# A change to a kernel

A Trainium2 kernel in Tile. Each change is traced through the code before it is run; then its result is given, and at the end why.

## The inputs

From the reference program:

~~~python
D_MODEL = 2048
BATCH = 1
SEQ = 256
DEPTH = 2
CHUNK = 64
Q_BLOCK = 128
N_A = DEPTH // 2
N_B = DEPTH - N_A
RWKV_HEAD = 64
RWKV_HEADS = D_MODEL // RWKV_HEAD
DECAY_LORA = max(32, int(round(1.8 * D_MODEL ** 0.5 / 32)) * 32)
AAA_LORA = max(32, int(round(1.8 * D_MODEL ** 0.5 / 32)) * 32)
GN_EPS = 64e-5
DIFF_HEADS = D_MODEL // 256
DIFF_HEAD_DIM = D_MODEL // DIFF_HEADS // 2
SUBLN_EPS = 1e-5
DEEPNORM_ALPHA = (2.0 * DEPTH) ** 0.25
DEEPNORM_BETA = (8.0 * DEPTH) ** -0.25
LN_EPS = 1e-5
DEPTH_2 = 1
NSA_HEADS = 8
NSA_KV_GROUPS = 2
NSA_HG = NSA_HEADS // NSA_KV_GROUPS
NSA_DK = 128
NSA_WIDTH = NSA_HEADS * NSA_DK
KV_W = NSA_KV_GROUPS * NSA_DK
CMP_BLOCK = 32
CMP_STRIDE = 16
SEL_BLOCK = 64
SEL_TOPN = 16
WINDOW = 512
FORCE = 1e4
NEG = -1e30
RET_HEADS = 4
RET_DK = 256
RET_DV = 256
RET_WIDTH = RET_HEADS * RET_DV
RET_CHUNK = 128
ROPE_BASE = 10000.0
GN_EPS_2 = 1e-6
MIX_WIDTH = NSA_WIDTH + RET_WIDTH
T5_BUCKETS = 32
T5_MAX_DIST = 128
D_FF = 4 * D_MODEL
def setup_inputs(seed=0):
    out = dict(first_inputs(seed))
    for name, value in second_inputs(seed + 1).items():
        if name != "x":
            out[name + "_2"] = value
    return out
def setup_inputs(seed=0):
    import zlib
    import numpy as np
    out = dict(_drawn_inputs(seed))
    spreads = {}
    factors = {'a_mu_lora': 3.639,
     'a_w1': 8.0,
     'a_w2': 8.0,
     'a_k_k': 5.708,
     'a_k_a': 3.93,
     'a_gn_g': 4.117,
     'a_gn_b': 8.0,
     'b_lambda': 8.0,
     'b_subln_g': 5.415,
     'cmp_pe_k_2': 8.0,
     'cmp_b1_k_2': 51.568,
     'cmp_b1_v_2': 8.0}
    for name, (base, spread) in spreads.items():
        noise = np.random.default_rng([zlib.crc32(name.encode()), seed]).standard_normal(out[name].shape)
        drawn = base * np.exp(spread * noise) if base else spread * noise
        out[name] = __import__('jax').numpy.asarray(drawn.astype(out[name].dtype))
    for name, factor in factors.items():
        out[name] = (out[name] * factor).astype(out[name].dtype)
    return out
~~~

## The kernel

This version passes the check below. Parts that the changes do not touch are left out, as marked.

~~~python
import math
from contextlib import ExitStack
import numpy as np
import concourse.bass as bass
import concourse.tile as tile
from concourse import mybir
F32 = mybir.dt.float32
FR = mybir.dt.float32r
AF = mybir.ActivationFunctionType
OP = mybir.AluOpType
AX = mybir.AxisListType.X
PS = bass.MemoryType.PSUM
DRAM = bass.MemoryType.DRAM
D = 2048
# ... lines 15 to 27 left out
def const_tables():
    c = {}
    p = np.arange(128)
    c["ident"] = np.eye(128, dtype=np.float32)
# ... lines 32 to 80 left out
def body(tc, I, out, dbg=None, stop=99):
    nc = tc.nc
    V, S, G, PE = nc.vector, nc.scalar, nc.gpsimd, nc.tensor
    dbg = dbg or {}
    with ExitStack() as ctx:
# ... lines 86 to 94 left out
        def mbank(*dims):
            t = pm.tile([128, 512], F32, tag="m", name="m")
            if dims:
                n = int(np.prod(dims))
                names = "abcd"[:len(dims)]
                return t[:, :n].rearrange(
                    f"p ({' '.join(names)}) -> p {' '.join(names)}", **{k: v for k, v in zip(names, dims)})
            return t
        def dump(name, src):
            if name in dbg:
                G.dma_start(dbg[name], src)
# ... lines 106 to 110 left out
        def load(pool, name, src, shape, eng=None, **kw):
            t = pool.tile(shape, F32, tag=name, name=name, **kw)
            (eng or S).dma_start(t, src)
            return t
        def bc_rows(src, n):
            return bass.AP(tensor=src.tensor, offset=src.offset, ap=[[0, 128], [1, n]])
# ... lines 117 to 121 left out
        S.copy(warm, mhalf)
        lnc = cst.tile([128, 15, KT], F32, name="lnc")
        def rpow(dst, src, n):
            G.tensor_tensor(dst, src, mhalf.to_broadcast([128, n]), op=OP.pow)
        def transpose(dst, src, n=128):
            PE.transpose(dst, src, ident[:n, :n])
# ... lines 128 to 134 left out
        def split_from(hlx, g, ks, ts, src):
            h, l = hlx.h[g][:, ks, ts], hlx.l[g][:, ks, ts]
            S.copy(h, src)
            V.tensor_sub(l, src, h.bitcast(F32))
        def tok_to_hl(hlx, g, src, tts=(0, 1)):
            if hlx.h[g] is None:
                hlx.alloc(g)
            for tt in tts:
                p = mbank(4, 128)
                for i in range(4):
                    transpose(p[:, i], src[:, tt, 128 * i:128 * i + 128])
                split_from(hlx, g, slice(0, 4), slice(128 * tt, 128 * tt + 128), p)
        soon, side = [], []
        raw0 = []
        def pop():
            q = soon or side
            if q:
                q.pop(0)()
        def stepped(steps):
            def go():
                if next(steps, "end") is None:
                    side.insert(0, go)
# ... lines 157 to 165 left out
        def flush():
            while soon or side:
                pop()
        def dense(hlx, w, n=512, ks=None, hook=None):
            acc = [pa.tile([128, 512], F32, tag="acc", name="acc") for _ in range(2)]
            ks = ks or list(range(KT))
            for q in range(0, len(ks), 2):
# ... lines 173 to 178 left out
                for i in range(2):
                    wh = hl.tile([128, 512], FR, tag="wh", name="wh")[:, :n]
                    wl = hl.tile([128, 512], FR, tag="wl", name="wl")[:, :n]
                    S.copy(wh, r[:, i])
# ... lines 183 to 186 left out
                    for tt in range(2):
# ... lines 188 to 190 left out
                        PE.matmul(o, a, wh, start=first, stop=False)
                        PE.matmul(o, a, wl, start=False, stop=False)
                        PE.matmul(o, b, wh, start=False, stop=last)
# ... lines 194 to 197 left out
        def norm_between(hlo, w, evac, finish, hlx, src, gain, offset, w_next, wp):
            def tr(g, tt):
                def go(acc):
                    if hlx.h[g] is None:
                        hlx.alloc(g)
                    p = mbank(4, 128)
                    y = wp.tile([128, 4, 128], F32, tag="y", name="y", bufs=3)
                    for i in range(4):
                        transpose(p[:, i], src[:, tt, 512 * g + 128 * i:512 * g + 128 * i + 128])
                    for i in range(4):
# ... lines 208 to 210 left out
                        else:
                            S.activation(y[:, i], p[:, i], AF.Identity, scale=gain[:, c], bias=offset[:, c])
                    split_from(hlx, g, slice(0, 4), slice(128 * tt, 128 * tt + 128), y)
                return go
            def first(acc):
                evac(0, 3, acc[0])
                finish(0)
# ... lines 218 to 224 left out
            finish(1)
# ... lines 226 to 228 left out
        def residual_ln(res_block, dst):
# ... lines 230 to 234 left out
            def finish(tt):
# ... lines 236 to 243 left out
            return evac, finish
        def gain_rows(dst, gain, offset, after=None):
            for j in range(4):
                for tt in range(2):
                    def piece(j=j, tt=tt):
                        d = dst[:, tt, 512 * j:512 * j + 512]
                        E = (G, V)[j % 2]
                        E.tensor_mul(d, d, gain[j])
                        E.tensor_add(d, d, offset[j])
                        if after:
                            after(tt, j)
                    side.append(piece)
        def rows_of(tiles, src, eng=None, w=D):
            n = D // len(tiles)
            for i, t in enumerate(tiles):
                for a in range(0, n, w):
                    b = min(w, n - a)
                    (eng or G).dma_start(t[:, a:a + b], bc_rows(src[n * i + a:n * i + a + b], b))
# ... lines 262 to 267 left out
        def lag_block(hlx, w, store, hooks, place=0):
# ... lines 269 to 271 left out
            def products(tt, k):
# ... lines 273 to 276 left out
                PE.matmul(acc[tt], a, wh, start=k == 0, stop=False)
                PE.matmul(acc[tt], a, wl, start=False, stop=False)
                PE.matmul(acc[tt], b, wh, start=False, stop=k == KT - 1)
            for step in range(KT + lag):
# ... lines 281 to 283 left out
                if step < KT:
# ... lines 285 to 294 left out
                    S.copy(wh, raw[:, step % 2])
# ... lines 296 to 307 left out
        with ExitStack() as actx:
# ... lines 309 to 327 left out
            ident = const("ident", eng=G)
# ... lines 329 to 348 left out
            def mixed(which, ahead=8):
                hx = HL()
                def pair(q):
# ... lines 352 to 356 left out
                    S.copy(h, ms)
# ... lines 358 to 391 left out
            def r_block(j, hook=None):
                acc = dense(hx, I["w_r"][j], hook=hook)
                rT = ap1.tile([128, 4, T], F32, tag="E", name="rT")
                def turn(tt, e):
                    p = mbank(4, 128)
# ... lines 397 to 402 left out
                for tt in range(2):
                    e = ap2.tile([128, 512], F32, tag="k0", name="ev")
                    S.copy(e, acc[tt])
# ... lines 406 to 409 left out
            pt = [mbank(256), mbank(256)]
# ... lines 411 to 416 left out
            def low_rank(q, li):
# ... lines 418 to 420 left out
                tc.keep_in_program_order(S.copy(wp[:, 0], w1))
# ... lines 422 to 425 left out
                S.copy(mh, ms)
                V.tensor_sub(ml, ms, mh.bitcast(F32))
                for i in range(2):
                    for n, (a, b) in enumerate(((0, mh), (0, ml), (1, mh))):
                        PE.matmul(pt[li], wp[:, a, i], b[:, i], start=q + i + n == 0, stop=q == 7 and i + n == 3)
            def low_rank_end():
                S.activation(hw[:96], pt[0][:96], AF.Tanh)
                S.copy(ha, pt[1][:96])
# ... lines 434 to 438 left out
            for q in range(8):
                for li in range(2):
                    side.append(lambda q=q, li=li: low_rank(q, li))
                    side.append(lambda: None)
            side.append(low_rank_end)
# ... lines 444 to 466 left out
            def k_block(j):
# ... lines 468 to 472 left out
                def turn(tt, w, src, dst, cp):
                    p = mbank(4, 128)
                    for i in range(4):
                        transpose(p[:, i], src[:, 128 * i:128 * i + 128])
# ... lines 477 to 480 left out
                for tt in range(2):
# ... lines 482 to 485 left out
                    S.copy(k1, acc[tt])
# ... lines 487 to 489 left out
                    V.reduce_sum(ss, sq, axis=AX)
# ... lines 491 to 493 left out
                    soon.append(lambda tt=tt, k1=k1: turn(tt, 1, k1, kT, S.copy))
# ... lines 495 to 500 left out
            def v_block(j, hook):
                acc = dense(hx, I["w_v"][j], hook=hook)
                for tt in range(2):
                    S.copy(vo[:, tt, 512 * j:512 * j + 512], acc[tt])
# ... lines 505 to 509 left out
            S.copy(tri, trif)
# ... lines 511 to 516 left out
            def wkv_prepare(gi, W):
# ... lines 518 to 523 left out
                zp = mbank(2, 256)
                for tt in range(2):
                    PE.matmul(zp[:, tt], hw[:, 128 * tt:128 * tt + 128], w2[:, 0], start=True, stop=True)
# ... lines 527 to 531 left out
                S.copy(sh, sig)
# ... lines 533 to 537 left out
                for ct in range(2):
                    ep = mbank(2, 2, 128)
                    for tt in range(2):
                        for i, part in enumerate((sh, sl)):
                            PE.matmul(ep[:, tt], part[:, tt, 128 * ct:128 * ct + 128], tri, start=i == 0, stop=i == 1)
# ... lines 543 to 547 left out
                zp = mbank(2, 256)
                tha = ap1.tile([128, 2, 256], F32, tag="tha", name="tha")
                f = ap1.tile([128, 2, 256], F32, tag="f", name="f")
                for ct in range(2):
                    PE.matmul(zp[:, ct], w2[:96, 1, 128 * ct:128 * ct + 128], ha, start=True, stop=True)
                for ct in range(2):
                    c = c0 + ct
                    S.activation(tha[:, ct], zp[:, ct], AF.Tanh, bias=a0h[:, c:c + 1], scale=0.5)
# ... lines 556 to 579 left out
                for ct in range(2):
                    ps = [mbank(4, 128) for _ in range(2)]
                    for ci in range(4):
                        tt, eo = divmod(ci, 2)
                        for h in range(2):
                            hb = slice(64 * h, 64 * h + 64)
                            PE.matmul(ps[h][:, ci], KB[hb, ct, tt, 2 * eo:2 * eo + 2],
# ... lines 587 to 591 left out
                bp = mbank(T)
                for ct in range(2):
                    PE.matmul(bp[32 * ct:32 * ct + 2], rkm[:, 2 * gi + ct], rj[:, ct], start=True, stop=True)
                for ct in range(2):
                    S.copy(bonT[32 * ct:32 * ct + 2], bp[32 * ct:32 * ct + 2])
# ... lines 597 to 619 left out
            def wkv_products(gi, W, KB, ZR, AT, ATe, PC, d2):
                KBt = ap2.tile([128, 2, 4, 128], F32, tag="KBt", name="KBt")
                for ct in range(2):
                    p = mbank(4, 128)
                    for i in range(4):
                        transpose(p[:, i], KB[:, ct, i // 2, 2 * (i % 2):2 * (i % 2) + 2])
                    S.copy(KBt[:, ct], p)
                yield 0.9
                Zt = ap1.tile([128, 2, 2, 128], F32, tag="Zt", name="Zt")
                p = mbank(2, 2, 128)
                for ct in range(2):
                    for tt in range(2):
                        for eo in range(2):
                            PE.matmul(p[64 * (1 - eo):64 * (1 - eo) + 64, ct, tt], ZR[:, ct, tt, 1 + eo], ident,
                                      start=True, stop=True)
                S.copy(Zt, p)
                bp = mbank(2, 64)
# ... lines 637 to 654 left out
            def wkv_run(gi, W, AT, ATe, ZR, KBt, PC, bon, xd, Zt):
                cols = slice(256 * gi, 256 * gi + 256)
                X, XT = xd[:, 0], xd[:, 1]
                Bs = [slice(64, 128), slice(0, 64)]
                Ks = [slice(0, 64), slice(64, 128)]
                def mm8(lhs, rhs):
                    p = mbank(8, 64)
                    for m in range(8):
                        for eo in range(2):
                            B = Bs[eo]
                            PE.matmul(p[B, m], lhs(m, eo, B), rhs(m, eo, B), start=True, stop=True)
# ... lines 666 to 683 left out
                S.copy(VU[0:64, :, 0], vg[0:64])
                S.copy(VU[64:128, :, 1], vg[64:128])
# ... lines 686 to 688 left out
                S.copy(AV, p)
                yield 1.1
                ps = [mbank(2, 2, 64) for _ in range(2)]
                for ct in range(2):
                    for tt in range(2):
                        for eo, h in ((0, 0), (1, 1), (0, 1), (1, 0)):
                            hb = slice(64 * h, 64 * h + 64)
                            PE.matmul(ps[eo][hb, ct, tt], Zt[Bs[eo], ct, tt, hb], XT2[Bs[eo], 4 * ct + 2 * h + tt],
# ... lines 697 to 701 left out
                for eo in range(2):
                    S.copy(VU[Bs[eo], :, eo], p[Bs[eo]].rearrange("p (a t) n -> p t a n", t=2))
# ... lines 704 to 707 left out
                for ci in range(4):
                    tt, eo = divmod(ci, 2)
                    B, K = Bs[eo], Ks[eo]
                    if ci in (1, 2):
                        zs = [mbank(2, 2, 64) for _ in range(2)]
                    if ci:
                        for ct in range(2):
                            for h in range(2):
                                hb = slice(64 * h, 64 * h + 64)
                                PE.matmul(zs[h][:, eo, ct], ZR[hb, ct, tt, 2 * eo:2 * eo + 2], St[hb, ct],
# ... lines 718 to 721 left out
                    if ci < 3:
                        sp = mbank(2, 64)
                        for ct in range(2):
                            for h in range(2):
                                hb = slice(64 * h, 64 * h + 64)
                                PE.matmul(sp[hb, ct], KBt[:, ct, ci, hb], VU[:, tt, eo, 2 * ct + h],
                                          start=True, stop=True)
                        Sn = ap2.tile([128, 2, 64], F32, tag="St", name="St")
                        src = sp
                        if ci:
                            V.tensor_add(Sn, sp, St)
                            src = Sn
                        V.tensor_mul(Sn, src, PC[:, :, ci:ci + 1].to_broadcast([128, 2, 64]))
                        St = Sn
                    if eo:
                        for ch in range(4):
                            for e in range(2):
                                PE.matmul(zs[ch % 2][Ks[e], e, ch // 2], AT[:, ch, 2 * tt + e, rc[e]],
                                          VU[:, tt, e, ch], start=False, stop=True, skip_group_check=True)
                        for h in range(2):
                            for e in range(2):
                                S.copy(yb[Ks[e], tt, h::2], zs[h][Ks[e], e])
                    yield 1.1
                W["f", gi] = dict(yb=yb, st=st, bon=bon, vg=vg)
            def wkv_finish(gi, yb, st, bon, vg):
# ... lines 747 to 750 left out
                V.reduce_sum(st[:, 0], y8, axis=AX)
                V.tensor_scalar(st[:, 0], st[:, 0], -1.0 / 64, None, op0=OP.mult)
                for i in range(8):
                    S.activation(sq[:, i], y8[:, i], AF.Square, bias=st[:, 0, i:i + 1], accum_out=st[:, 1, i:i + 1])
# ... lines 755 to 786 left out
            def finish(gi):
# ... lines 788 to 805 left out
            def program():
                while soon or side:
# ... lines 808 to 810 left out
                for gi in range(8):
# ... lines 812 to 816 left out
                    if gi:
                        gs.append((finish(gi - 1), 0.1, *SP[2]))
                    yield from merge(*gs)
                yield from finish(7)
# ... lines 821 to 882 left out
        def block_T(dst, acc, wp, scale=None):
            def turn(tt, e):
                p = mbank(4, 128)
# ... lines 886 to 888 left out
            for tt in range(2):
                e = wp.tile([128, 512], F32, tag="ev", name="ev")
                if scale is None:
                    S.copy(e, acc[tt])
# ... lines 893 to 898 left out
        with ExitStack() as bctx:
            b1 = bctx.enter_context(tc.tile_pool(name="b1", bufs=1))
            b2 = bctx.enter_context(tc.tile_pool(name="b2", bufs=2))
# ... lines 902 to 906 left out
            V.reduce_sum(lm[:, 0:2], lv[:, :, 0], axis=AX)
# ... lines 908 to 915 left out
            early = b1.tile([128, 2, D], F32, tag="ob", name="early")
            gain_rows(x1, rows_of([early[:, 0]], I["ln_g0"]), rows_of([early[:, 1]], I["ln_b0"]))
# ... lines 918 to 921 left out
            for j in range(4):
                acc = dense(hx1, I["w_vb"][j])
                for tt in range(2):
                    S.copy(vt[:, tt, 512 * j:512 * j + 512], acc[tt])
# ... lines 926 to 928 left out
            def diff_head(h, qT):
                bias = b2.tile([128, 384], F32, tag="bias", name="bias")
                G.tensor_scalar(bias, dist, -(2.0 ** -(h + 1)), None, op0=OP.mult)
                ss = sm.tile([128, 2], F32, tag="bss", name="bss")
                sbs, aTs, ops = [], [], []
                for tt in range(2):
                    nk = 128 * (tt + 1)
                    p = mbank(2, nk)
                    for m in range(2):
                        PE.matmul(p[:, m], qT[:, 2 * (h % 2) + m, 128 * tt:128 * tt + 128], kT[:, 2 * h + m, :nk],
                                  start=True, stop=True)
                    sb = b2.tile([128, 2, 256], F32, tag="sb", name="sb", bufs=4)[:, :, :nk]
                    V.scalar_tensor_tensor(sb, p, scale,
                                           bias[:, None, 128 * tt:128 * tt + nk].to_broadcast([128, 2, nk]),
# ... lines 943 to 945 left out
                    V.reduce_max(mx[:, 0:2], sb, axis=AX)
                    V.tensor_scalar(mx[:, 0:2], mx[:, 0:2], -1.0, None, op0=OP.mult)
                    for m in range(2):
                        S.activation(sb[:, m], sb[:, m], AF.Exp, bias=mx[:, m:m + 1], accum_out=sums[:, m:m + 1])
# ... lines 950 to 956 left out
                for tt in range(2):
                    pT = mbank(2, 128)
# ... lines 959 to 964 left out
                for tt in range(2):
                    o = mbank(256)
                    for k in range(tt + 1):
                        PE.matmul(o, aTs[tt][:, k], vt[:, k, 256 * h:256 * h + 256], start=k == 0, stop=k == tt)
                    oe = b2.tile([128, 256], F32, tag="oe", name="oe")
                    junk = b2.tile([128, 256], F32, tag="junk", name="junk")
                    S.copy(oe, o)
# ... lines 972 to 978 left out
            for j in range(4):
# ... lines 980 to 982 left out
                for h in (2 * j, 2 * j + 1):
                    heads.append(diff_head(h, qT))
                side.append(stepped(in_turn(heads)))
            hob = HL()
            for j in range(4):
                acc = dense(hx1, I["w_qg"][4 + j])
                flush()
                for tt in range(2):
                    silu_gate(ob[:, tt, 512 * j:512 * j + 512], acc[tt], b2)
                hob.alloc(j, yp_)
                soon.append(lambda j=j: tok_to_hl(hob, j, ob[:, :, 512 * j:512 * j + 512]))
            flush()
            dump("kb", kT)
            dump("ob", ob)
        def rms_stats(parts, n=2):
            r = sm.tile([128, n], F32, tag=f"rms{n}", name="rms")
            V.reduce_sum(r, parts, axis=AX)
            V.tensor_scalar(r, r, 1.0 / D, RMS_EPS, op0=OP.mult, op1=OP.add)
            rpow(r, r, n)
            return r
        def square_part(src, tt, j, parts, wp):
            junk = wp.tile([128, 512], F32, tag="ev", name="jk")
            S.activation(junk, src[:, tt, 512 * j:512 * j + 512], AF.Square, accum_out=parts[:, tt, j:j + 1])
        ssC = cst.tile([128, 3, 2, 4], F32, name="ssC")
        with tc.tile_pool(name="lnb", bufs=2) as wp:
            gm = wp.tile([128, 8, KT], F32, tag="gm", name="gm", bufs=1)
            for i in range(2):
                V.tensor_mul(gm[:, i], lnc[:, 2 + i], lnc[:, 4])
            acc_c = norm_between(hob, I["w_ob"], *residual_ln(
                lambda tt, j: x1[:, tt, 512 * j:512 * j + 512], x2), hx2, x2, gm[:, 0], gm[:, 1], I["w_in0"][2], wp)
        if stop_here(3):
            return
        hm = HL()
        hx3 = HL()
        with ExitStack() as cctx:
            c1 = cctx.enter_context(tc.tile_pool(name="c1", bufs=1))
            c2 = cctx.enter_context(tc.tile_pool(name="c2", bufs=2))
            cd = cctx.enter_context(tc.tile_pool(name="cd", bufs=1, space=DRAM))
            wg = c1.tile([128, 4, KT, 32], F32, tag="rt1", name="wg")[:, 0]
            G.dma_start(wg, I["w_gate"])
            few = c1.tile([128, 128], F32, name="few")
            t5t, v31, cb1 = few[:33, 0:8], few[:, 8:9], few[:, 10:12]
            peT = few[:, 16:80].rearrange("p (v l) -> p v l", v=2)
            kcT = few[:, 80:112].rearrange("p (g n) -> p g n", g=2)
            G.dma_start(t5t, I["t5"])
            oneh = load(c1, "oneh", I["onehot"], [33, 384], G)
            t5s = c1.tile([8, 384], F32, name="t5s")
            t5d = cd.tile([8, 384], F32, name="t5d")
            T5 = c1.tile([128, 8, 256], F32, name="T5")
            t5r = cd.tile([128, 8, 384], F32, name="t5r")
            def t5_table():
                p = mbank(384)
                PE.matmul(p[:8], t5t, oneh, start=True, stop=True)
                V.tensor_copy(t5s, p[:8])
                G.dma_start(t5d, t5s)
                G.dma_start(t5r, bass.AP(tensor=t5d.tensor, offset=t5d.offset, ap=[[0, 128], [384, 8], [1, 384]]))
                G.dma_start(T5, bass.AP(tensor=t5r.tensor, offset=t5r.offset + 127,
                                        ap=[[8 * 384 - 1, 128], [384, 8], [1, 256]]))
            G.dma_start(v31, I["consts"][:, _OFF["v31"][0]:_OFF["v31"][0] + 1])
            cos, sin = const("cos", c1, G), const("sin", c1, G)
            ret = const("ret", c1, G)
            G.dma_start(peT, I["pe"])
            G.dma_start(cb1, I["cmp_b1"])
            cw2 = load(c1, "cw2", I["cmp_w2"], [128, 2, 128], G)
            early = [c1.tile([128, 2, 1024], F32, tag=n_, name="early") for n_ in ("vr", "orr")]
            cT = early[1][:, 0].rearrange("p (a n) -> p a n", a=4)
            cAB = early[0][:, 0].rearrange("p (v g n) -> p v g n", v=2, g=2)
            cw1 = early[0][:, 1].rearrange("p (b l n) -> p b l n", b=2, l=4)
            rs2 = cst.tile([128, 2], F32, name="rs2")
            rs2h = cst.tile([128, 2], F32, name="rs2h")
            places = [yp_.tile([128, 1024], F32, tag=f"x{n_}{i}", name="early") for n_ in "hl" for i in range(2)]
            gain_rows(x2, rows_of(places[:2], I["ln_g1"], nc.sync, 512), rows_of(places[2:], I["ln_b1"], nc.sync, 512),
                      lambda tt, j: square_part(x2, tt, j, ssC[:, 0], c2))
            acc_q = dense(hx2, I["w_in0"][0])
            flush()
            dump("x2", x2)
            V.tensor_copy(rs2, rms_stats(ssC[:, 0]))
            V.tensor_scalar(rs2h, rs2, 0.5, None, op0=OP.mult)
            qaT = c1.tile([128, 8, T], F32, name="qaT")
            kcat = c1.tile([128, 2, 2, T], F32, name="kcat")
# ... lines 1063 to 1070 stand in the diff
                    if i == 0:
                        for ver in range(2):
                            V.tensor_add(cAB[:, ver].rearrange("p g (n l) -> p g n l", l=16),
                                         cT[:, 2 * kv:2 * kv + 2].rearrange("p g (n l) -> p g n l", l=16),
                                         peT[:, kv, None, None, 16 * ver:16 * ver + 16].to_broadcast([128, 2, 16, 16]))
                        fetch(0)
                        fetch(1)
                        return
# ... lines 1079 to 1091 stand in the diff
                    S.activation(z[:, 1], z[:, 1], AF.Tanh, scale=math.sqrt(2.0 / math.pi))
                    V.tensor_scalar(z[:, 1], z[:, 1], 0.5, 0.5, op0=OP.mult, op1=OP.add)
                    V.tensor_mul(z[:, 2], z[:, 0], z[:, 1])
                def finish():
                    if kv == 0:
                        p = mbank(2, 15)
                        PE.matmul(p, cw2[:, 0], z[:, 2], start=True, stop=True)
                        V.tensor_copy(kcT[:, :, :15], p)
                    else:
                        p = mbank(2, 128)
# ... lines 1102 to 1108 stand in the diff
                whl = c1.tile([128, 2 * KT, 2, 32], FR, tag="rt0", name="whl")[:, :KT]
                S.copy(whl[:, :, 0], wg)
                V.tensor_sub(whl[:, :, 1], wg, whl[:, :, 0].bitcast(F32))
                p = mbank(256)
                for k in range(KT):
                    g, kk = divmod(k, 4)
                    PE.matmul(p[:64], whl[:, k], hx2.h[g][:, kk], start=k == 0, stop=k == KT - 1,
                              skip_group_check=True)
                    PE.matmul(p[:32], whl[:, k, 0], hx2.l[g][:, kk], start=False, stop=k == KT - 1,
                              skip_group_check=True)
                S.copy(gT, p[:64])
            def gate_finish():
                for tt in range(2):
                    p = mbank(64)
                    transpose(p, gT[:, 128 * tt:128 * tt + 128], 64)
                    V.tensor_copy(gates[:, tt], p[:, 0:24])
                    V.tensor_add(gates[:, tt], gates[:, tt], p[:, 32:56])
                    S.activation(gates[:, tt], gates[:, tt], AF.Tanh, scale=rs2h[:, tt:tt + 1])
                V.tensor_scalar(gates, gates, 0.5, 0.5, op0=OP.mult, op1=OP.add)
            ck, cv = compress(0), compress(1)
            side += [gate_products, ck[0], gate_finish] + ck[1:9] + [t5_table, ck[9]] + cv[:2] + [ck[10]] + cv[2:]
            for j in range(2):
                block_T(qaT[:, 4 * j:4 * j + 4], dense(hx2, I["w_in0"][1]) if j else acc_q, c2, rs2)
            for i in range(2):
                acc = dense(hx2, I["w_in0"][3 + i])
                for tt in range(2):
                    e = c2.tile([128, 512], F32, tag="ev", name="ev")
                    S.activation(e[:, :256], acc[tt][:, :256], AF.Copy, scale=rs2[:, tt:tt + 1])
                    S.activation(vcat[:, i, tt], acc[tt][:, 256:], AF.Copy, scale=rs2[:, tt:tt + 1])
                    def turn_k(i=i, tt=tt, e=e):
                        p = mbank(2, 128)
                        for g in range(2):
                            transpose(p[:, g], e[:, 128 * g:128 * g + 128])
                        V.tensor_copy(kcat[:, :, i, 128 * tt:128 * tt + 128], p)
                    soon.append(turn_k)
            def nsa_head(h):
                g = h // 4
                scores, turned = [], []
                for tt in range(2):
                    nk, nc_ = 128 * (tt + 1), (7, 15)[tt]
                    p, pc = mbank(2, nk), mbank(16)
                    q = qaT[:, h, 128 * tt:128 * tt + 128]
                    PE.matmul(p, q, kcat[:, g, :, :nk], start=True, stop=True)
                    PE.matmul(pc[:, :nc_], q, kcT[:, g, :nc_], start=True, stop=True)
                    sb = c2.tile([128, 2, 256], F32, tag="sb", name="sb")[:, :, :nk]
                    sc = c2.tile([128, 16], F32, tag="sc", name="sc")[:, :nc_]
                    V.scalar_tensor_tensor(sb, p, scale, T5[:, h, None, 256 - nk:256].to_broadcast([128, 2, nk]),
                                           op0=OP.mult, op1=OP.add)
                    V.scalar_tensor_tensor(sc, pc[:, :nc_], scale, T5[:, h, (159, 31)[tt]::16],
                                           op0=OP.mult, op1=OP.add)
                    mx = sm.tile([128, 3], F32, tag="cmx", name="cmx")
                    sums = sm.tile([128, 3], F32, tag="csums", name="csums")
                    V.reduce_max(mx[:, 1:3], sb, axis=AX)
                    V.reduce_max(mx[:, 0:1], sc, axis=AX)
                    V.tensor_scalar(mx, mx, -1.0, None, op0=OP.mult)
                    for i, t in enumerate((sc, sb[:, 0], sb[:, 1])):
                        S.activation(t, t, AF.Exp, bias=mx[:, i:i + 1], accum_out=sums[:, i:i + 1])
                    V.reciprocal(sums, sums)
                    V.tensor_mul(sums, sums, gates[:, tt, 3 * h:3 * h + 3])
                    if tt == 0:
                        V.tensor_mul(sums[:, 0:1], sums[:, 0:1], v31)
                    for i, t in enumerate((sc, sb[:, 0], sb[:, 1])):
                        V.tensor_scalar(t, t, sums[:, i:i + 1], None, op0=OP.mult)
                    scores.append((sb, sc))
                yield
                for tt in range(2):
                    nc_ = (7, 15)[tt]
                    sb, sc = scores[tt]
                    pT, pcT = mbank(4, 128), mbank(128)
                    n = 2 * (tt + 1)
                    for i in range(2):
                        for k in range(tt + 1):
                            transpose(pT[:, i * (tt + 1) + k], sb[:, i, 128 * k:128 * k + 128])
                    transpose(pcT[:nc_], sc)
                    aT = c2.tile([128, 4, 128], F32, tag="aT", name="aT")
                    acT = c2.tile([16, 128], F32, tag="acT", name="acT")
                    S.copy(aT[:, :n], pT[:, :n])
                    V.tensor_copy(acT[:nc_], pcT[:nc_])
                    turned.append((aT, acT))
                yield
                oT = mbank(256)
                for tt in range(2):
                    nc_ = (7, 15)[tt]
                    aT, acT = turned[tt]
                    o = oT[:, 128 * tt:128 * tt + 128]
                    for i in range(2):
                        for k in range(tt + 1):
                            PE.matmul(o, vcat[:, i, k, 128 * g:128 * g + 128], aT[:, i * (tt + 1) + k],
                                      start=i + k == 0, stop=False)
                    PE.matmul(o, vc[:nc_, g], acT[:nc_], start=False, stop=True)
                if h % 4 == 0:
                    hm.alloc(h // 4, yp_)
                split_from(hm, h // 4, h % 4, slice(0, T), oT)
            rT_ = {}
            for which in range(2):
                rt = c1.tile([128, 8, T], F32, tag=f"rt{which}", name="rt")
                rT_[which] = rt
                for j in range(2):
                    side.append(stepped(nsa_head(2 * which + j)))
                    acc = dense(hx2, I["w_in1"][2 * which + j])
                    for tt in range(2):
                        e = c2.tile([128, 512], F32, tag="ev", name="ev")
                        S.activation(e, acc[tt], AF.Copy, scale=rs2[:, tt:tt + 1])
                        a, b = (c2.tile([128, 4, 128], F32, tag=g_, name="ro") for g_ in ("th", "gz"))
# ... lines 1213 to 1217 left out
                        def turn_r(rt=rt, j=j, tt=tt, a=a):
                            p = mbank(4, 128)
# ... lines 1220 to 1225 left out
            def ret_head(h):
                p = mbank(384)
                for d in range(2):
                    PE.matmul(p[:, :256], rT_[1][:, 2 * h + d, :128], rT_[0][:, 2 * h + d], start=d == 0, stop=d == 1)
                for d in range(2):
                    PE.matmul(p[:, 256:], rT_[1][:, 2 * h + d, 128:], rT_[0][:, 2 * h + d, 128:],
# ... lines 1232 to 1236 left out
                o = mbank(2, 256)
                PE.matmul(o[:, 0], it[:, :128], vh[:, 0], start=True, stop=True)
                PE.matmul(o[:, 1], it[:, 128:256], vh[:, 0], start=True, stop=False)
                PE.matmul(o[:, 1], it[:, 256:], vh[:, 1], start=False, stop=True)
# ... lines 1241 to 1251 left out
            for j in range(2):
                side.append(stepped(nsa_head(4 + j)))
# ... lines 1254 to 1256 left out
                for h in (2 * j, 2 * j + 1):
                    side.append(stepped(ret_head(h)))
            for j in range(2):
                side.append(stepped(nsa_head(6 + j)))
# ... lines 1261 to 1270 left out
            if "mixT" in dbg:
                for gq in range(2):
                    for lo, t in ((0, hm.h[gq]), ):
# ... lines 1274 to 1298 left out
        with ExitStack() as mctx:
# ... lines 1300 to 1315 left out
            def evac_down(qd, tt, j, acc):
                sl = slice(512 * j, 512 * j + 512)
                d = dn[:, tt, sl]
                if qd == 0:
                    S.copy(d, acc)
# ... lines 1321 to 1405 left out
~~~

## The check

Each version is built for the chip and then run in the instruction-level simulator with its race detector on. The run must end, and the outputs must be finite and agree with the reference within bounds. A version can fail by a data race, a semaphore race, a deadlock, NaN or inf, wrong values, a read of memory that it has not written, or a refusal by the build. The simulator fills memory that was never written with NaN and refuses most reads of bytes that still belong to an earlier tile. Tile gives a tile its slot at its first write; tiles of one tag take their slots in the order in which the code first writes them, while other ready work may be reordered; a deadlock over slots is found when the kernel is built.

## Change 1, to the kernel above

~~~diff
--- before.py
+++ after.py
@@ -1063,8 +1063,12 @@
             vcat = c1.tile([128, 2, 2, 256], F32, name="vcat")
             block_T(cT, acc_c, c2, rs2)
             vc = c1.tile([16, 2, 128], F32, name="vc")
+            fold = early[1][:, 1, 512:544]
+            V.reduce_sum(fold, ident.rearrange("p (j r) -> p r j", j=4), axis=AX)
             def compress(kv):
-                hp = mbank(2, 15)
+                hp = mbank(128)
+                hs = early[1][:, 1, 256 + 128 * kv:384 + 128 * kv]
+                hz = mbank(2, 16)
                 def fetch(i):
                     nc.sync.dma_start(cw1[:, i % 2], I["cmp_w1"][kv, :, 4 * i:4 * i + 4])
                 def piece(i):
@@ -1079,13 +1083,19 @@
                     i -= 1
                     for l in range(4 * i, 4 * i + 4):
                         ver, lo = divmod(l, 16)
-                        src = cAB[:, ver].rearrange("p g (n l) -> p g n l", l=16)
-                        PE.matmul(hp, cw1[:, i % 2, l % 4], src[:, :, ver:ver + 15, lo], start=l == 0, stop=l == 31)
+                        src = cAB[:, ver].rearrange("p g (n l) -> p (g n) l", l=16)
+                        PE.matmul(hp[32 * (l % 4):32 * (l % 4) + 31], src[:, ver:ver + 31, lo], cw1[:, i % 2, l % 4],
+                                  start=l < 4, stop=l >= 28)
                     if i < 6:
                         fetch(i + 2)
                 z = c2.tile([128, 3, 2, 15], F32, tag="cz", name="cz")
+                def copies():
+                    V.memset(hs, 0.0)
+                    for j in range(4):
+                        (V.tensor_copy, S.copy)[j % 2](hs[32 * j:32 * j + 31], hp[32 * j:32 * j + 31])
                 def gelu():
-                    S.activation(z[:, 0], hp, AF.Identity, bias=cb1[:, kv:kv + 1])
+                    PE.matmul(hz.rearrange("p g n -> p (g n)"), hs, fold, start=True, stop=True)
+                    S.activation(z[:, 0], hz[:, :, :15], AF.Identity, bias=cb1[:, kv:kv + 1])
                     V.tensor_mul(z[:, 1], z[:, 0], z[:, 0])
                     V.tensor_scalar(z[:, 1], z[:, 1], 0.044715, 1.0, op0=OP.mult, op1=OP.add)
                     V.tensor_mul(z[:, 1], z[:, 1], z[:, 0])
@@ -1102,7 +1112,7 @@
                         for g in range(2):
                             PE.matmul(p[:15, g], z[:, 2, g], cw2[:, 1], start=True, stop=True)
                         V.tensor_copy(vc[:15], p[:15])
-                return [(lambda i=i: piece(i)) for i in range(9)] + [gelu, finish]
+                return [(lambda i=i: piece(i)) for i in range(9)] + [copies, gelu, finish]
             gates = c1.tile([128, 2, 64], F32, name="gates")[:, :, :24]
             gT = early[1][:64, 1, 0:256]
             def gate_products():
~~~

### Trace

1. The hunks in order.
 - Hunk 1a: a new view `fold = early[1][:, 1, 512:544]`, written once by `V.reduce_sum` from `ident`.
 - Hunk 1b: `hp` changes from `mbank(2, 15)` to `mbank(128)`. New names are `hs`, 128 columns of `early[1][:, 1]` per `kv`, and `hz = mbank(2, 16)`, on PSUM tag "m".
 - Hunk 2a: the matmul swaps operands. `cAB` is now stationary and `cw1` moving, and the output goes to partitions `32 * (l % 4)` with 31 rows, `start=l < 4`, `stop=l >= 28`.
 - Hunk 2b: a new step `copies` moves `hp` to `hs`. `gelu` begins with a matmul of `hs` by `fold` into `hz`, and reads `hz[:, :, :15]`.
 - Hunk 3: the returned list becomes nine pieces plus `[copies, gelu, finish]`, 12 entries where there were 11.

2. Do the new SBUF views overlap live data? `early[1]` is [128, 2, 1024]. `cT` takes all of `[:, 0]`. In `[:, 1]`, `gT` takes columns 0:256, `hs` takes 256:384 for kv 0 and 384:512 for kv 1, and `fold` takes 512:544. The four ranges in `[:, 1]` are disjoint and end below 1024.

3. Is `fold` the intended matrix? `ident.rearrange("p (j r) -> p r j", j=4)` maps column 32j + r to (r, j). The sum over j gives 1 at (p, r) exactly when p % 32 == r. The shape is [128, 32], the operands are in SBUF, and the reduction is along the free dimension, which VectorE can do. `ident` was loaded long before, since earlier transposes use it.

4. The piece matmuls, by hand. `cAB[:, ver]` is [128, 2, 256], contiguous, and `"p g (n l) -> p (g n) l"` makes it 32 rows by 16.
 - l = 0: ver 0, lo 0, rows 0..30, output partitions 0:31, `start` true.
 - l = 3: output partitions 96:127, `start` true.
 - l = 17: ver 1, lo 1, rows 1..31, output partitions 32:63, accumulating.
 - l = 31: ver 1, lo 15, output partitions 96:127, `stop` true.
 Output row m holds group 0, block m for m = 0..14, and group 1, block m - 16 for m = 16..30. Row 15 mixes the groups but is finite, because all of `cAB` was written by piece 0.

5. Could one quadrant's `start` wipe another's partial sum in the shared bank? The Trainium skill's PSUM page states that on trn2 the cleared region is the bank times the 32-partition quadrants the matmul writes. The four outputs start at 0, 32, 64 and 96, each 31 rows inside one quadrant. The four `start` flags therefore clear four different regions, once each, before any accumulation there.

6. Are the tile positions legal? Contraction covers all 128 partitions, so there is one row tile. The column positions are 0, 32, 64 and 96, which the Trainium skill's tensor engine page allows. The output is 128 fp32 columns, 512 bytes of a 2 KiB bank.

7. `copies`: `V.memset(hs, 0.0)` fills all 128 partitions, then four copies write 31 rows each. Rows 31, 63, 95 and 127 of `hp` were not written by any matmul, and they are not read: `hp[32 * j:32 * j + 31]` stops short of them. In `hs` those four rows hold the memset's zero. Writers of `hs` sit on VectorE and ScalarE with overlapping bytes, and these are ordinary tile accesses whose order Tile generates. The PSUM bank reads by the two engines are in one tensor, where Tile serialises them too.

8. `gelu`: the product is `hs.T @ fold`, [128, 32]. Column r sums the four quadrants' row r, so column 16g + n is group g, block n. `hz` viewed as (2, 16) and cut to `[:, :, :15]` gives exactly the 2 by 15 that `z[:, 0]` expects. Columns 15 and 31 are dropped, so the mixed row never reaches `z`. The arithmetic is that of the old `hp`.

9. Slots on tag "m". `hz` is created beside `hp` but first written in `gelu`, after `copies` has read `hp`. A slot is taken at first write, so `hp` and `hz` of one kv do not pin two banks through the pieces. The number of slots is in lines left out. No circular wait shows in the printed lines, since `hp`'s last reader needs no further "m" tile.

10. Who runs the 12 entries? With the new list, `ck[0]` to `ck[8]` are pieces, `ck[9]` is `copies`, `ck[10]` is `gelu`, `ck[11]` is `finish`. The consuming line is outside the hunks and keeps its old text: `side += [gate_products, ck[0], gate_finish] + ck[1:9] + [t5_table, ck[9]] + cv[:2] + [ck[10]] + cv[2:]`. Expanded for kv 0, it runs pieces 0..8, then `copies`, then `cv[0]`, `cv[1]`, then `gelu`. `ck[11]` appears nowhere. For kv 1, `cv[:2]` and `cv[2:]` together cover all 12.
 In the old version `ck[9]` was `gelu` and `ck[10]` was `finish`, so the same line reached everything. The extra entry shifts the indices, and kv 0's `finish` is dropped.

11. What does the dropped `finish` write? Its kv 0 branch holds `PE.matmul(p, cw2[:, 0], z[:, 2], ...)` and `V.tensor_copy(kcT[:, :, :15], p)`. `kcT = few[:, 80:112]`. Other printed writers of `few` are `t5t` (columns 0:8), `v31` (8:9), `cb1` (10:12) and `peT` (16:80). None touches columns 80:112. No other printed line writes `kcT`.

12. Who reads it? `nsa_head` executes `PE.matmul(pc[:, :nc_], q, kcT[:, g, :nc_], ...)` for every head, starting with the first head queued, with nc_ = 7 then 15. With g = 0 and nc_ = 7 this reads `few` columns 80:87 on 128 partitions. Nothing in this tile has written them. `c1` opens after `b1`, `b2` and the earlier phase's pools have closed, so the bytes may be an earlier tile's leftovers or untouched memory. The simulator refuses the former; both are a read of unwritten data. Were a NaN to pass, it would go through `V.scalar_tensor_tensor(sc, ...)`, the Exp and on into `hm`.

13. Remaining places. kv 1's path is complete: `finish` writes `vc[:15]`, and `nsa_head` reads `vc[:nc_, g]`. `cv[0]` rewrites `cAB` and `cw1` after kv 0's last piece, with the overlaps visible in tile accesses. kv 0's `z[:, 2]` is computed and then unread, which harms nothing.

14. Weighing. The reworked arithmetic, quadrants and views hold up. The one fault is certain on every schedule: `ck[11]` is never queued, so `kcT` is read without ever being written, beginning with the first `nsa_head`. The forecast is a failure on a read of memory this kernel never wrote under that name; NaN in the scores is the second-likeliest form of the same fault.

Verdict before the run: it reads memory that it has not written, or goes out of bounds (chance of passing: 3 in 100).

### Result

The version read memory that it had not written, or went out of bounds.

~~~text
RuntimeError: Attempt to read data for sbuf tensor few_12402 (id: 2278) accessed memory that's potentially conflicting with
  - lw_11948 (line 222, 
~~~

## Trying a fix

Steps 10 to 12 found it. `few_12402` is the tile behind `kcT`, whose writer `ck[11]` is never queued; `lw_11948`, with its line 222, is the earlier tile whose bytes the read met. The message is cut there. Slicing `ck[10:]` queues `gelu`, then `finish`.

~~~diff
--- before.py
+++ after.py
@@ -1137,5 +1137,5 @@
                 V.tensor_scalar(gates, gates, 0.5, 0.5, op0=OP.mult, op1=OP.add)
             ck, cv = compress(0), compress(1)
-            side += [gate_products, ck[0], gate_finish] + ck[1:9] + [t5_table, ck[9]] + cv[:2] + [ck[10]] + cv[2:]
+            side += [gate_products, ck[0], gate_finish] + ck[1:9] + [t5_table, ck[9]] + cv[:2] + ck[10:] + cv[2:]
             for j in range(2):
                 block_T(qaT[:, 4 * j:4 * j + 4], dense(hx2, I["w_in0"][1]) if j else acc_q, c2, rs2)
~~~

All 12 entries of each list now run, in order, and `kcT` is written before the first `nsa_head` is queued on `side`. The queue grows from 26 to 27 entries, so later steps slip by one pop; a tag reused in left-out lines could object. `finish` adds one short-lived "m" tile while kv 1's `hp` is live, as the original did. The first run stopped before any value was compared, so a hidden numeric fault remains possible, though the arithmetic recounts correctly. Chance of passing: 87 in 100.

The patched version passed the check.

The pass confirms that queueing `ck[11]` cures the fault; the patched version was not run on a chip. It keeps the whole change, but no run tested the new matmuls, `fold` or `hs` alone. It gives up the two `cv` entries that once stood between `gelu` and `finish`. The forecast says "`kcT` is written before the first `nsa_head` is queued"; the printed lines show only that `finish` is queued ahead of it.

## Why change 1 failed

The deciding rule is the checker's refusal of bytes that still belong to an earlier tile, given with the check and shown by the message. That `kcT` is never written follows from the code.

In the passing kernel the queue line was safe because the list had 11 entries: `ck[9]` was `gelu` and `ck[10]` was `finish`.

On a chip (not run) the code alone settles that the scores would use leftover bytes as compressed keys, so the chip would be harmed too.

The trace in hindsight. Step 10 decided it, by expanding the queue line against the 12-entry list; steps 11 and 12 carried the missing `finish` to `kcT` and its reader, and they hold. Step 12 left two forms of the failure open, leftover bytes or untouched memory; the message settles that an earlier tile's bytes were met. Step 9 rested on an unprinted slot count for tag "m". The patched version builds and passes, so no slot deadlock arises there, and its outputs, with the reworked matmuls, `fold` and `hs` in use, agree with the reference in the simulator.

To carry over. When a change lengthens a list of deferred steps, expand each place that indexes or slices that list and confirm that every entry is still queued, above all the last one that writes a result read later.
